# A change to a kernel

A Trainium2 kernel in Tile for eight cores. Each change is traced through the code before it is run; then its result is given, and at the end why.

## The inputs

From the reference program:

~~~python
D_MODEL = 2048
BATCH = 1
SEQ = 256
DEPTH = 1
D_FF = 5632
GLA_HEADS = 4
GLA_DK = 128
GLA_DV = 256
GLA_CHUNK = 64
GLA_GATE_RANK = 16
GLA_GATE_NORMALIZER = 16.0
MOBA_HEADS = 8
MOBA_HEAD_DIM = 128
MOBA_BLOCK = 256
MOBA_TOPK = 3
MOBA_QUERY_CHUNK = 16
ALIBI_MAX_BIAS = 8.0
NORM_EPS = 1e-6
GLA_QK_WIDTH = GLA_HEADS * GLA_DK
GLA_V_WIDTH = GLA_HEADS * GLA_DV
MOBA_WIDTH = MOBA_HEADS * MOBA_HEAD_DIM
MIX_WIDTH = GLA_V_WIDTH + MOBA_WIDTH
IN_SIZES = (GLA_QK_WIDTH, GLA_QK_WIDTH, GLA_V_WIDTH, GLA_V_WIDTH, GLA_GATE_RANK, MOBA_WIDTH, MOBA_WIDTH, MOBA_WIDTH)
IN_WIDTH = 2 * GLA_QK_WIDTH + 2 * GLA_V_WIDTH + GLA_GATE_RANK + 3 * MOBA_WIDTH
kernel_name = "hybrid_gla_moba_macaron_layer"
_drawn_inputs = setup_float32
def setup_float32(seed: int = 0) -> dict:
    key = jax.random.key(0)
    ks = jax.random.split(key, 18)
    L = DEPTH
    def normal(k, shape, fan_in):
        return jax.random.normal(k, shape, jnp.float32) * (fan_in ** -0.5)
    def gain(k, shape):
        return 1.0 + 0.05 * jax.random.normal(k, shape, jnp.float32)
    return {
        "x": jax.random.normal(ks[0], (BATCH, SEQ, D_MODEL), jnp.float32),
        "ffn1_pre_norm": gain(ks[1], (L, D_MODEL)),
        "ffn1_w_gate": normal(ks[2], (L, D_MODEL, D_FF), D_MODEL),
        "ffn1_w_up": normal(ks[3], (L, D_MODEL, D_FF), D_MODEL),
        "ffn1_w_down": normal(ks[4], (L, D_FF, D_MODEL), D_FF),
        "ffn1_post_norm": gain(ks[5], (L, D_MODEL)),
        "mix_pre_norm": gain(ks[6], (L, D_MODEL)),
        "w_in": normal(ks[7], (L, D_MODEL, IN_WIDTH), D_MODEL),
        "gla_w_decay_up": normal(ks[8], (L, GLA_GATE_RANK, GLA_QK_WIDTH), GLA_GATE_RANK),
        "gla_b_decay": 0.05 * jax.random.normal(ks[9], (L, GLA_QK_WIDTH), jnp.float32),
        "gla_out_norm": gain(ks[10], (L, GLA_DV)),
        "w_out": normal(ks[11], (L, MIX_WIDTH, D_MODEL), MIX_WIDTH),
        "mix_post_norm": gain(ks[12], (L, D_MODEL)),
        "ffn2_pre_norm": gain(ks[13], (L, D_MODEL)),
        "ffn2_w_gate": normal(ks[14], (L, D_MODEL, D_FF), D_MODEL),
        "ffn2_w_up": normal(ks[15], (L, D_MODEL, D_FF), D_MODEL),
        "ffn2_w_down": normal(ks[16], (L, D_FF, D_MODEL), D_FF),
        "ffn2_post_norm": gain(ks[17], (L, D_MODEL)),
    }
def setup_float32(seed=0):
    import zlib
    import numpy as np
    out = dict(_drawn_inputs(seed))
    spreads = {}
    factors = {'gla_b_decay': 4.357, 'ffn2_post_norm': 3.577}
    for name, (base, spread) in spreads.items():
        noise = np.random.default_rng([zlib.crc32(name.encode()), seed]).standard_normal(out[name].shape)
        drawn = base * np.exp(spread * noise) if base else spread * noise
        out[name] = jnp.asarray(drawn.astype(out[name].dtype))
    for name, factor in factors.items():
        out[name] = (out[name] * factor).astype(out[name].dtype)
    return out
def setup_inputs():
    return {k: jnp.asarray(v).astype(jnp.bfloat16) for k, v in setup_float32(0).items()}
~~~

## The kernel

This version passes the check below.

~~~python
import contextlib
from collections import deque
import ml_dtypes
import numpy as np
import concourse.bass as bass
from concourse import mybir
from concourse.libnrt import PhysicalAddress
from concourse.replica_groups import get_dma_mask_from_physical, logical_to_physical_core_id
C8 = ("core_a", "core_b", "hbm")
BF = mybir.dt.bfloat16
F32 = mybir.dt.float32
AF = mybir.ActivationFunctionType
ALU = mybir.AluOpType
AX = mybir.AxisListType
GROUPS = [list(range(8))]
D = 2048
FF = 704
EPS = 1e-6
def input_shard_spec():
    return {
        "ffn1_w_gate": (None, None, C8),
        "ffn1_w_up": (None, None, C8),
        "ffn1_w_down": (None, C8, None),
        "ffn2_w_gate": (None, None, C8),
        "ffn2_w_up": (None, None, C8),
        "ffn2_w_down": (None, C8, None),
        "gla_w_decay_up": (None, None, ("core_a", "core_b")),
        "gla_b_decay": (None, ("core_a", "core_b")),
        "gla_out_norm": (None, "hbm"),
    }
def const_tables():
    t = np.arange(128)
    s = np.arange(256)
    da = np.where(t[:, None] >= s[None, :128], s[None, :128] - t[:, None], -1e30)
    db = np.where(t[:, None] + 128 >= s[None, :], s[None, :] - t[:, None] - 128, -1e30)
    f32 = np.concatenate(
        [
            da,
            db,
            (t[:, None] <= t[None, :]) / 16.0,
            (t[:, None] <= t[None, :]) * 1.0,
            (t[:, None] // 8 == t[None, :] // 8) * 1.0,
        ],
        axis=1,
    ).astype(np.float32)
    small = np.concatenate(
        [np.eye(128), (t[:, None] % 16 == np.arange(16)[None, :]) * 1.0], axis=1
    ).astype(ml_dtypes.bfloat16)
    core = np.zeros((8, 128, 16), np.float32)
    for c in range(8):
        core[c, :, 0] = 2.0 ** (-(c + 1))
        core[c, :, 1] = 128.0 ** -0.5 if c % 2 == 0 else 1.0
        core[c, :, 8 + 2 * (c // 2)] = 1.0
        core[c, :, 8 + 2 * (c // 2) + 1] = 1.0
    return f32, small, core.reshape(8 * 128, 16)
def kernel(tc, ins, outs):
    nc = tc.nc
    f32_np, small_np, core_np = const_tables()
    ftab = nc.inline_tensor(f32_np, name="ftab")
    stab = nc.inline_tensor(small_np, name="stab")
    ctab = nc.inline_tensor(core_np, name="ctab")
    pid = nc.sync.partition_id()
    vpid = nc.vector.partition_id()
    spid = nc.scalar.partition_id()
    out2d = outs[0][0]
    with contextlib.ExitStack() as es:
        nc.scalar.preload_act_table_set("natural_log_exp_and_others")
        cp = es.enter_context(tc.sbuf_pool(name="const", bufs=1))
        wp = es.enter_context(tc.sbuf_pool(name="weights", bufs=1))
        sp = es.enter_context(tc.sbuf_pool(name="acts", bufs=1))
        tp = es.enter_context(tc.sbuf_pool(name="tmp", bufs=2))
        pgu = es.enter_context(tc.psum_pool(name="pgu", bufs=2))
        pdn = es.enter_context(tc.psum_pool(name="pdn", bufs=4))
        psm = es.enter_context(tc.psum_pool(name="psm", bufs=2))
        xsb = sp.tile([128, 2, D], BF, name="xsb")
        xin = ins["x"][0].rearrange("(h p) d -> p h d", p=128)
        nc.sync.dma_start(out=xsb[:, 0, :], in_=xin[:, 0, :])
        small = cp.tile([128, 144], BF, name="small")
        nc.scalar.dma_start(out=small[:], in_=stab[:, :])
        idb = small[:, 0:128]
        sel = small[:, 128:144]
        norms_bf = cp.tile([128, 6, 16], BF, name="norms_bf")
        NORMS = ["ffn1_pre_norm", "ffn1_post_norm", "mix_pre_norm", "mix_post_norm", "ffn2_pre_norm", "ffn2_post_norm"]
        nc.scalar.dma_start(out=norms_bf[:, 0, :], in_=ins[NORMS[0]][0].rearrange("(p k) -> p k", p=128))
        nc.sync.dma_start(out=xsb[:, 1, :], in_=xin[:, 1, :])
        fcon = cp.tile([128, f32_np.shape[1]], F32, name="fcon")
        DA = fcon[:, 0:128]
        DB = fcon[:, 128:384]
        UT = fcon[:, 384:512]
        CM = fcon[:, 512:640]
        TM = fcon[:, 640:768]
        ccon = cp.tile([128, 16], F32, name="ccon")
        pending = deque()
        last = [None]
        clock = [0.0]
        dma_t = [36.5]
        hold = [0]
        popped = [0]
        sent = [None, None]
        def start(us, out, in_, now):
            if now:
                nc.sync.dma_start(out=out, in_=in_)
            else:
                pending.append((us, out, in_))
        def flush(n):
            for _ in range(n):
                us, out, in_ = pending.popleft()
                popped[0] += 1
                nc.sync.dma_start(out=out, in_=in_)
        def after(inst, other, why):
            tc.add_manual_dep(
                inst.ins,
                other.ins.name,
                mybir.DependencyInfo(mybir.DependencyClass.Sync, mybir.DependencyReason.DATA),
                reason=why,
            )
        def pop():
            us, out, in_ = pending.popleft()
            popped[0] += 1
            d = nc.sync.dma_start(out=out, in_=in_)
            after(d, last[0], "pace")
            if sent[0] is not None:
                after(d, sent[0], "queue")
            sent[0], sent[1] = sent[1], d
            dma_t[0] = max(dma_t[0], clock[0]) + us
        def pump():
            while pending and hold[0] == 0 and dma_t[0] < clock[0] + 1.0:
                pop()
        def need(left):
            while len(pending) > left:
                pop()
        def need_win():
            while pending and popped[0] < tail:
                pop()
        def load_ffn(pre, now):
            g3 = ins[pre + "_w_gate"][0].rearrange("(p k) n -> p k n", p=128)
            u3 = ins[pre + "_w_up"][0].rearrange("(p k) n -> p k n", p=128)
            wd = ins[pre + "_w_down"][0]
            tx = wp.tile([128, 16, 768], BF, name="tx")
            ty = wp.tile([128, 16, 640], BF, name="ty")
            for a, b in ((0, 8), (8, 16)):
                start(2.0, tx[:, a:b, 0:320], g3[:, a:b, 0:320], now)
            for a, b in ((0, 8), (8, 16)):
                start(1.6, ty[:, a:b, 0:256], u3[:, a:b, 0:256], now)
            for a in range(0, 16, 4):
                start(1.2, ty[:, a : a + 4, 256:640], g3[:, a : a + 4, 320:704], now)
                start(1.4, tx[:, a : a + 4, 320:768], u3[:, a : a + 4, 256:704], now)
            wds = []
            for c in range(5):
                w = wp.tile([128, D], BF, name=f"wd{c}")
                r0 = c * 128 + (64 if c >= 2 else 0)
                start(1.6, w[:], wd[r0 : r0 + 128, :], now)
                wds.append(w)
            w = wp.tile([128, 1024], BF, name="wd5")
            start(0.4, w[0:64, :], wd[256:320, 0:1024], now)
            start(0.4, w[64:128, :], wd[256:320, 1024:2048], now)
            wds.append(w)
            return tx, ty, wds
        W1 = load_ffn("ffn1", True)
        for i in range(1, 6):
            nc.sync.dma_start(out=norms_bf[:, i, :], in_=ins[NORMS[i]][0].rearrange("(p k) -> p k", p=128))
        nc.sync.dma_start(out=fcon[:], in_=ftab[:, :])
        nc.sync.dma_start(out=ccon[:], in_=ctab[bass.ds(pid * 128, 128), :])
        SLOPE = ccon[:, 0:1]
        PSC = ccon[:, 1:2]
        PMASK = ccon[:, 8:16]
        wdb = cp.tile([32, 128], BF, name="wdb")
        nc.sync.dma_start(out=wdb[0:16, :], in_=ins["gla_w_decay_up"][0])
        nc.sync.dma_start(out=wdb[16:17, :], in_=ins["gla_b_decay"][:, :])
        gnb = cp.tile([128, 128], BF, name="gnb")
        nc.sync.dma_start(out=gnb[:], in_=ins["gla_out_norm"][0:1, :].to_broadcast([128, 128]))
        w_in = ins["w_in"][0]
        win = wp.tile([128, 16, 784], BF, name="win")
        wo = wp.tile([128, 2, D], BF, name="wo")
        hd = pid // 2
        par = pid % 2
        def load_win(us, dst, off, n, a, b):
            src = w_in[:, off : off + n] if isinstance(off, int) else w_in[:, bass.ds(off, n)]
            start(us, win[:, a:b, dst : dst + n], src.rearrange("(p k) n -> p k n", p=128)[:, a:b, :], False)
        WT2, WF1, WT1, WF2 = 0, 144, 272, 528
        load_win(0.5, 128, 3072, 16, 0, 16)
        for a in (0, 8):
            load_win(1.5, 0, pid * 128 + 5136, 128, a, a + 8)
        for a in (0, 8):
            load_win(1.5, WF1, par * 512 + hd * 128, 128, a, a + 8)
        for a in (0, 8):
            load_win(1.6, WT1, par * 1024 + hd * 256 + 1024, 256, a, a + 8)
        for a in (0, 8):
            load_win(1.6, WF2, par * 1024 + hd * 256 + 3088, 256, a, a + 8)
        flush(4)
        wtok_bf = cp.tile([128, 3, 256], BF, name="wtok_bf")
        for i, nm in enumerate(NORMS[1::2]):
            nc.sync.dma_start(
                out=wtok_bf[:, i, :],
                in_=ins[nm][0].rearrange("(j c) -> j c", c=256).unsqueeze(0).to_broadcast([16, 8, 256]),
            )
        xtok = cp.tile([128, 2, 256], BF, name="xtok")
        for h in range(2):
            nc.sync.dma_start(
                out=xtok[:, h, :],
                in_=ins["x"][0, bass.ds(pid * 16 + h * 128, 16), :].rearrange("t (j c) -> (t j) c", c=256),
            )
        tail = len(pending)
        start(1.6, wo[:, 0, :], ins["w_out"][0, bass.ds(pid * 128, 128), :], False)
        start(1.6, wo[:, 1, :], ins["w_out"][0, bass.ds(pid * 128 + 1024, 128), :], False)
        onesf = cp.tile([128, 128], F32, name="onesf")
        nc.gpsimd.memset(onesf[:], 1.0)
        epst = cp.tile([128, 1], F32, name="epst")
        nc.gpsimd.memset(epst[:], EPS)
        lnh = cp.tile([128, 1], F32, name="lnh")
        nc.gpsimd.memset(lnh[:], float(np.log(0.5)))
        def rsqrt(out, in_, n, mul=1.0):
            nc.scalar.activation(out, in_, AF.Ln, bias=epst[:], scale=1.0 / n)
            nc.scalar.activation(out, out, AF.Exp, scale=-0.5, bias=0.0 if mul == 1.0 else lnh[:])
        nw = cp.tile([128, 6, 16], F32, name="nw")
        nc.scalar.copy(nw[:, 0, :], norms_bf[:, 0, :])
        def nwb(i):
            return nw[:, i, :].unsqueeze(2).to_broadcast([128, 16, 16])
        class PE:
            @staticmethod
            def matmul(*a, **kw):
                last[0] = nc.tensor.matmul(*a, **kw)
            @staticmethod
            def transpose(*a, **kw):
                last[0] = nc.tensor.transpose(*a, **kw)
        done = {}
        streams = []
        def spawn(prio, gen):
            streams.append([prio, 0.0, None, gen])
            streams.sort(key=lambda e: e[0])
        def run():
            while streams:
                pump()
                best = None
                for e in streams:
                    if e[2] is not None:
                        if e[2] not in done:
                            continue
                        e[1], e[2] = max(e[1], done[e[2]]), None
                    if e[1] <= clock[0]:
                        best = e
                        break
                if best is None:
                    clock[0] = min(e[1] for e in streams if e[2] is None)
                    continue
                try:
                    kind, val = next(best[3])
                except StopIteration:
                    streams.remove(best)
                    continue
                if kind == "c":
                    clock[0] += val
                elif kind == "w":
                    best[1] = clock[0] + val
                else:
                    best[2] = val
        xT = sp.tile([128, 16, 256], BF, name="xT")
        selq = cp.tile([128, 8, 128], BF, name="selq")
        nc.gpsimd.memset(selq[:], 0.0)
        for j in range(8):
            nc.gpsimd.tensor_copy(selq[:, j, j::8], sel)
        htok = [xtok[:, h, :] for h in range(2)]
        hres = [sp.tile([128, 16, 16], F32, name=f"hres{h}") for h in range(2)]
        rbc1 = sp.tile([128, 256], F32, name="rbc1")
        rcol1 = [sp.tile([128, 1], F32, name=f"rcol1_{h}") for h in range(2)]
        def startup():
            ssqs = []
            yield ("w", 3.9)
            for h in range(2):
                for g in range(4):
                    if h == 0 or g >= 2:
                        pt = pdn.tile([128, 4, 128], BF, name="dn")
                    else:
                        pt = psm.tile([128, 4, 128], BF, name="sm")
                    for k in range(4):
                        PE.transpose(pt[:, k, :], xsb[:, h, g * 4 + k :: 16], idb)
                    c = h * 128
                    if (h, g) in ((0, 1), (1, 1), (1, 3)):
                        for k in range(4):
                            nc.scalar.mul(xT[:, g * 4 + k, c : c + 128], pt[:, k, :], nw[:, 0, g * 4 + k : g * 4 + k + 1])
                        nc.scalar.copy(hres[h][:, g * 4 : g * 4 + 4, :], pt[:, :, bass.ds(spid * 16, 16)])
                    else:
                        nc.vector.tensor_tensor(
                            xT[:, g * 4 : g * 4 + 4, c : c + 128],
                            pt[:],
                            nw[:, 0, g * 4 : g * 4 + 4].unsqueeze(2).to_broadcast([128, 4, 128]),
                            op=ALU.mult,
                        )
                        nc.vector.tensor_copy(hres[h][:, g * 4 : g * 4 + 4, :], pt[:, :, bass.ds(vpid * 16, 16)])
                    yield ("c", 0.45)
            done["xT"] = clock[0] + 1.0
            for h in range(2):
                ssq = tp.tile([128, 1], F32, name="xssq")
                junk = tp.tile([128, D], BF, name="src")
                nc.scalar.activation(junk[:], xsb[:, h, :], AF.Square, accum_out=ssq[:])
                ssqs.append(ssq)
            for h in range(2):
                rsqrt(rcol1[h][:], ssqs[h][:], D)
            yield ("w", 4.0)
            for h in range(2):
                dg = tp.tile([128, 128], F32, name="dg")
                nc.vector.tensor_scalar(dg[:], idb, ssqs[h][:], None, op0=ALU.mult)
                pb = psm.tile([128, 128], F32, name="sm")
                PE.matmul(pb[:], lhsT=onesf[:], rhs=dg[:], start=True, stop=True)
                rsqrt(rbc1[:, h * 128 : h * 128 + 128], pb[:], D)
                yield ("c", 0.3)
            for i, sc in enumerate([1.0, 0.5, 1.0, 1.0, 1.0, 0.5]):
                if i:
                    nc.scalar.mul(nw[:, i, :], norms_bf[:, i, :], sc)
            nc.scalar.copy(gnw[:], gnb[:])
            done["rbc1"] = clock[0]
        def gu_weight(W, b, which, k):
            tx, ty, _ = W
            if b == 5:
                return tx[:, k, 256:384]
            if b < 2:
                return (tx if which == 0 else ty)[:, k, b * 128 : b * 128 + 128]
            if which == 0:
                return ty[:, k, b * 128 : b * 128 + 128]
            return tx[:, k, 128 + b * 128 : 256 + b * 128]
        def gu_evac(p, b, n, rbc, aT, col):
            if b < 5:
                g, u, m = p[:, 0, :], p[:, 1, :], 128
            else:
                g, u, m = p[0:64, 0, :], p[64:128, 0, :], 64
            t1 = tp.tile([128, n], F32, name="t1")
            nc.vector.tensor_tensor(t1[0:m, :], g, rbc[0:m, :], op=ALU.mult)
            gm = tp.tile([128, n], F32, name="gm")
            nc.vector.tensor_tensor(gm[0:m, :], t1[0:m, :], u, op=ALU.mult)
            e = tp.tile([128, n], F32, name="e")
            nc.scalar.activation(e[0:m, :], t1[0:m, :], AF.Exp, scale=-1.0)
            nc.vector.tensor_scalar(e[0:m, :], e[0:m, :], 1.0, None, op0=ALU.add)
            nc.vector.reciprocal(e[0:m, :], e[0:m, :])
            nc.vector.tensor_tensor(aT[0:m, b, col : col + n], gm[0:m, :], e[0:m, :], op=ALU.mult)
            if b == 5:
                nc.vector.tensor_tensor(aT[64:128, b, col : col + n], gm[0:m, :], e[0:m, :], op=ALU.mult)
        def gu_block(W, b, rhs, n, rbc, aT, col):
            p = pgu.tile([128, 2, n], F32, name="gu")
            for which in range(2 if b < 5 else 1):
                for k in range(16):
                    PE.matmul(p[:, which, :], lhsT=gu_weight(W, b, which, k), rhs=rhs(k), start=k == 0, stop=k == 15)
                yield ("c", 16 * n / 1950.0)
            gu_evac(p, b, n, rbc(), aT, col)
        def down(W, aT, col, rcol, src, early=0):
            wds = W[2]
            ps = [pdn.tile([128, 512], F32, name="dn") for _ in range(4)]
            def mm(c, i):
                PE.matmul(
                    ps[i][:], lhsT=aT[:, c, col : col + 128], rhs=wds[c][:, i * 512 : i * 512 + 512], start=c == 0, stop=False
                )
            for c in range(early):
                for i in range(4):
                    mm(c, i)
                yield ("c", 4 * 512 / 1950.0)
            for j in range(2):
                for c in range(early, 5):
                    mm(c, j)
                    mm(c, j + 2)
                    yield ("c", 2 * 512 / 1950.0)
                for i in (j, j + 2):
                    r0 = 64 * (i // 2)
                    PE.matmul(
                        ps[i][:],
                        lhsT=aT[r0 : r0 + 64, 5, col : col + 128],
                        rhs=wds[5][r0 : r0 + 64, j * 512 : j * 512 + 512],
                        start=False,
                        stop=True,
                    )
                nc.vector.tensor_scalar(src[:, j * 512 : j * 512 + 512], ps[j][:], rcol[:], None, op0=ALU.mult)
                nc.scalar.activation(src[:, j * 512 + 1024 : j * 512 + 1536], ps[j + 2][:], AF.Copy, scale=rcol[:])
                yield ("c", 0.35)
        nex = [0]
        def exchange_rs(src):
            nex[0] += 1
            rv = sp.tile([128, D], BF, name="rv", bufs=2)
            with tc.collective(replica_groups=GROUPS, shared_outs=[rv[:]], sems=1, stream=f"rs{nex[0]}") as cc:
                inc = cc.remote_dma_broadcast_einops(
                    rv[:], src[:], remote_sem=cc.sems[0], rearrange="R (S a) c -> S (R a) c"
                )
                cc.wait_inc(cc.sems[0], inc, acquire=[rv[:]])
            return rv
        def exchange_ag(pay, n, h):
            nex[0] += 1
            ag = sp.tile([128, 8, n], F32, name=f"ag_h{h}")
            with tc.collective(replica_groups=GROUPS, shared_outs=[ag[:]], sems=1, stream=f"ag{nex[0]}") as cc:
                inc = cc.remote_dma_broadcast_einops(ag[:], pay, remote_sem=cc.sems[0], repeat="R p c -> S p R c")
                cc.wait_inc(cc.sems[0], inc, acquire=[ag[:]])
            return ag
        def colsum(dst, sq):
            nc.vector.tensor_reduce(dst, sq.rearrange("p k a -> p a k"), axis=AX.X, op=ALU.add)
        def token_norm(rv, h, i, out):
            pr = psm.tile([128, 256], F32, name="sm")
            for j in range(8):
                PE.matmul(pr[:], lhsT=selq[:, j, :], rhs=rv[:, j * 256 : j * 256 + 256], start=j == 0, stop=j == 7)
            yield ("c", 1.05)
            sq = tp.tile([128, 256], F32, name="sq")
            cs = tp.tile([128, 1], F32, name="cst")
            nc.scalar.activation(sq[:], pr[:], AF.Square, accum_out=cs[:])
            fw = tp.tile([128, 256], F32, name="fw")
            nc.vector.tensor_tensor(fw[:], pr[:], wtok_bf[:, i, :], op=ALU.mult)
            yield ("w", 0.6)
            pn = psm.tile([128, 1], F32, name="sm")
            PE.matmul(pn[:], lhsT=TM, rhs=cs[:], start=True, stop=True)
            r = tp.tile([128, 1], F32, name="rt")
            rsqrt(r[:], pn[:], D, 1.0 if i == 1 else 0.5)
            nc.vector.scalar_tensor_tensor(out, fw[:], r[:], htok[h], op0=ALU.mult, op1=ALU.add)
        def keep_tokens(rv, h, i):
            ht = sp.tile([128, 256], F32, name=f"htok{h}", bufs=2)
            yield from token_norm(rv, h, i, ht[:])
            htok[h] = ht[:]
        def reduce_norm(src, h, ipost, ipre, key, res):
            rv = exchange_rs(src)
            yield ("w", 3.3)
            if ipre is None:
                pay = tp.tile([128, 128], F32, name="payf")
                yield from token_norm(rv, h, 2, pay[:].bitcast(BF))
                yield ("w", 1.0)
                res[h] = exchange_ag(pay[:], 128, h)
                done[key] = clock[0] + 3.0
                return
            hr = hres[h]
            pr = psm.tile([128, 16, 16], F32, name="sm")
            for k in range(16):
                PE.matmul(pr[:, k, :], lhsT=rv[:, k::16], rhs=sel, start=True, stop=True)
            yield ("c", 0.95)
            sq = tp.tile([128, 16, 16], F32, name="sq")
            nc.scalar.activation(sq[:], pr[:], AF.Square)
            cs = tp.tile([128, 16], F32, name="cs")
            colsum(cs[:], sq[:])
            fw = tp.tile([128, 16, 16], F32, name="fw")
            nc.vector.tensor_tensor(fw[:], pr[:], nwb(ipost), op=ALU.mult)
            yield ("w", 1.0)
            pn = psm.tile([128, 16], F32, name="sm")
            PE.matmul(pn[:], lhsT=onesf[:], rhs=cs[:], start=True, stop=True)
            r = tp.tile([128, 16], F32, name="r")
            rsqrt(r[:], pn[:], D)
            nc.vector.tensor_tensor(fw[:], fw[:], r[:].unsqueeze(1).to_broadcast([128, 16, 16]), op=ALU.mult)
            nc.vector.tensor_tensor(hr[:], fw[:], hr[:], op=ALU.add)
            pay = tp.tile([128, 16, 9], F32, name="pay")
            pv = pay[:].rearrange("p a k -> p (a k)")
            pb = pv.bitcast(BF).rearrange("p (a k) -> p k a", k=18)
            sq2 = tp.tile([128, 16, 16], F32, name="sq")
            nc.scalar.activation(sq2[:], hr[:], AF.Square)
            nc.vector.tensor_tensor(pb[:, 0:16, :], hr[:], nwb(ipre), op=ALU.mult)
            colsum(pay[:, :, 8], sq2[:])
            yield ("w", 1.8)
            res[h] = exchange_ag(pv, 144, h)
            done[key] = clock[0] + 3.0
            yield from keep_tokens(rv, h, ipost // 2)
        def stats(ag):
            sst = tp.tile([128, 128], F32, name="sst")
            nc.vector.tensor_copy(sst[:], ag[:].rearrange("p r c -> p (r c)")[:, 8::9])
            flat = sst[:]
            p1 = psm.tile([128, 128], F32, name="sm")
            PE.matmul(p1[:], lhsT=onesf[:], rhs=flat, start=True, stop=True)
            rbc = tp.tile([128, 128], F32, name="rbc")
            rsqrt(rbc[:], p1[:], D)
            p2 = psm.tile([128, 1], F32, name="sm")
            PE.matmul(p2[:], lhsT=flat, rhs=onesf[:, 0:1], start=True, stop=True)
            rcol = tp.tile([128, 1], F32, name="rcol")
            rsqrt(rcol[:], p2[:], D)
            return rbc, rcol
        def ag_rhs(ag):
            v = ag[:].rearrange("p r c -> p (r c)").bitcast(BF)
            return lambda k: v[:, k::18]
        aT = sp.tile([128, 6, 256], BF, name="aT")
        NB2 = 3
        ag1 = [None, None]
        ag2 = [None, None]
        agf = [None, None]
        def ffn1():
            yield ("until", "xT")
            ps = [pgu.tile([128, 2, 256], F32, name="gu") for _ in range(2)]
            for which in range(2):
                for b, k0, k1 in ((0, 0, 8), (1, 0, 8), (0, 8, 16), (1, 8, 16)) if which == 0 else ((0, 0, 16), (1, 0, 16)):
                    for k in range(k0, k1):
                        PE.matmul(
                            ps[b][:, which, :],
                            lhsT=gu_weight(W1, b, which, k),
                            rhs=xT[:, k, :],
                            start=k == 0,
                            stop=k == 15,
                        )
                    yield ("c", (k1 - k0) * 0.131)
                    if which == 1:
                        if b == 0:
                            yield ("until", "rbc1")
                        gu_evac(ps[b], b, 256, rbc1[:], aT, 0)
            for b in range(2, NB2):
                yield from gu_block(W1, b, lambda k: xT[:, k, :], 256, lambda: rbc1[:], aT, 0)
            for h in range(2):
                c = h * 128
                for b in range(NB2, 6):
                    yield from gu_block(
                        W1, b, lambda k: xT[:, k, c : c + 128], 128, lambda: rbc1[:, c : c + 128], aT, c
                    )
                src = tp.tile([128, D], BF, name="src")
                yield from down(W1, aT, c, rcol1[h], src, early=4 if h == 0 else 0)
                spawn(1 + h, reduce_norm(src, h, 1, 2, f"ag1_{h}", ag1))
            W2[0] = load_ffn("ffn2", False)
        glrT = sp.tile([32, 2, 128], BF, name="glrT")
        nc.gpsimd.memset(glrT[:], 1.0)
        ATm = sp.tile([128, 3, 128], BF, name="ATm")
        nc.gpsimd.memset(ATm[:], 0.0)
        gnw = cp.tile([128, 128], F32, name="gnw")
        gv = [sp.tile([128, 128], BF, name=f"gv{h}") for h in range(2)]
        mv = [sp.tile([128, 128], BF, name=f"mv{h}") for h in range(2)]
        mkT = sp.tile([128, 256], BF, name="mkT")
        kxA = sp.tile([128, 128], BF, name="kxA")
        oTs = [sp.tile([128, 2, 128], BF, name=f"oT{h}") for h in range(2)]
        sc = 128.0 ** -0.5
        def fblock(rhs, o):
            p = pgu.tile([128, 128], F32, name="gu")
            for k in range(16):
                PE.matmul(p[:], lhsT=win[:, k, o : o + 128], rhs=rhs(k), start=k == 0, stop=k == 15)
            return p
        vpar = vpid % 2
        W2 = [None]
        def pair_exchange(h, which, snd, n):
            rcv = sp.tile([128, n], BF, name=f"rcv{which}{h}")
            with tc.collective(replica_groups=GROUPS, shared_outs=[rcv[:]], sems=1, stream=f"pair{which}{h}") as cc:
                for arm in tc.SwitchCoreId([mybir.EngineType.Pool], n=128):
                    here = arm.pa.phys
                    there = logical_to_physical_core_id(arm.logical ^ 1, arm.node_id_4, trn_type="TRN2")
                    pa = PhysicalAddress.from_phys(there)
                    cc.remote_dma(
                        rcv[:],
                        snd[:],
                        remote_sem=cc.sems[0],
                        pid=pa.pnc,
                        routing_id=arm.pa.rid,
                        dma_engine_mask=get_dma_mask_from_physical(here, there),
                    )
                cc.wait_inc(cc.sems[0], 16, acquire=[rcv[:]])
            return rcv
        def mixer(h):
            yield ("until", f"ag1_{h}")
            ag = ag1[h]
            rhs = ag_rhs(ag)
            if h == 0:
                need_win()
            ysb = tp.tile([128, 2, 3, 128], BF, name="ysb")
            snd = tp.tile([128, 3, 128], BF, name="snd")
            pt2 = pdn.tile([128, 144], F32, name="dn")
            for k in range(16):
                PE.matmul(pt2[:], lhsT=rhs(k), rhs=win[:, k, WT2 : WT2 + 144], start=k == 0, stop=k == 15)
            rbc, rcol = stats(ag)
            yield ("c", 1.6)
            glr = tp.tile([128, 16], BF, name="glr")
            nc.vector.tensor_scalar(glr[:], pt2[:, 128:144], rcol[:], None, op0=ALU.mult)
            gt = {}
            spawn(3 + h, gla(h, glr, gt))
            nc.vector.tensor_scalar(mv[h][:], pt2[:, 0:128], rcol[:], None, op0=ALU.mult)
            pf1 = fblock(rhs, WF1)
            nc.vector.scalar_tensor_tensor(snd[:, 0, :], pf1[:], PSC, rbc[:], op0=ALU.mult, op1=ALU.mult)
            yield ("c", 1.05)
            pt1 = pdn.tile([128, 2, 128], F32, name="dn")
            for k in range(16):
                PE.matmul(
                    pt1[:].rearrange("p a b -> p (a b)"),
                    lhsT=rhs(k),
                    rhs=win[:, k, WT1 : WT1 + 256],
                    start=k == 0,
                    stop=k == 15,
                )
            nc.vector.tensor_scalar(snd[:, 1, :], pt1[:, bass.ds(1 - vpar, 1), :], rcol[:], None, op0=ALU.mult)
            rcv1 = pair_exchange(h, "a", snd[:, 0:2, :].rearrange("p a b -> p (a b)"), 256)
            nc.vector.tensor_scalar(ysb[:, bass.ds(vpar, 1), 1, :], pt1[:, bass.ds(vpar, 1), :], rcol[:], None, op0=ALU.mult)
            nc.vector.tensor_copy(ysb[:, bass.ds(vpar, 1), 0, :], snd[:, 0, :])
            yield ("c", 2.1)
            spawn(3 + h, gla_in(h, gt, ysb, rcv1))
            pf2 = pgu.tile([128, 2, 128], F32, name="gu")
            for i in range(2):
                for k in range(16):
                    PE.matmul(
                        pf2[:, i, :],
                        lhsT=win[:, k, WF2 + i * 128 : WF2 + i * 128 + 128],
                        rhs=rhs(k),
                        start=k == 0,
                        stop=k == 15,
                    )
            nc.vector.scalar_tensor_tensor(
                snd[:, 2, :], pf2[:, bass.ds(1 - vpar, 1), :], PSC, rbc[:], op0=ALU.mult, op1=ALU.mult
            )
            rcv2 = pair_exchange(h, "b", snd[:, 2, :], 128)
            nc.vector.scalar_tensor_tensor(
                ysb[:, bass.ds(vpar, 1), 2, :], pf2[:, bass.ds(vpar, 1), :], PSC, rbc[:], op0=ALU.mult, op1=ALU.mult
            )
            yield ("c", 2.1)
            spawn(5 + h, moba(h, ysb, rcv2))
            yield ("until", f"moba{h}")
            yield ("until", f"gla{h}")
            oT = oTs[h]
            src = tp.tile([128, D], BF, name="src")
            for j in range(4):
                p = pdn.tile([128, 512], F32, name="dn")
                for i in (1, 0):
                    PE.matmul(
                        p[:], lhsT=oT[:, i, :], rhs=wo[:, i, j * 512 : j * 512 + 512], start=i == 1, stop=i == 0
                    )
                if j % 2 == 0:
                    nc.vector.tensor_copy(src[:, j * 512 : j * 512 + 512], p[:])
                else:
                    nc.scalar.copy(src[:, j * 512 : j * 512 + 512], p[:])
                yield ("c", 0.52)
            spawn(1 + h, reduce_norm(src, h, 3, 4, f"ag2_{h}", ag2))
        def gla_in(h, gt, ysb, rcv):
            yield ("w", 1.3)
            nc.vector.tensor_copy(ysb[:, bass.ds(1 - vpar, 1), 0:2, :].rearrange("p o a b -> p (o a b)"), rcv[:])
            gt["qs"], gt["ks"] = ysb[:, 0, 0, :], ysb[:, 1, 0, :]
            done[f"qk{h}"] = clock[0] + 0.2
            yield ("w", 0.3)
            nc.scalar.copy(gv[h][:], ysb[:, 0, 1, :])
            gsrc = ysb[:, 1, 1, :]
            ge = tp.tile([128, 128], F32, name="ge")
            nc.scalar.activation(ge[:], gsrc, AF.Exp, scale=-1.0)
            nc.vector.tensor_scalar(ge[:], ge[:], 1.0, None, op0=ALU.add)
            nc.vector.reciprocal(ge[:], ge[:])
            gw = tp.tile([128, 128], F32, name="gw")
            nc.vector.tensor_tensor(gw[:], gsrc, gnw[:], op=ALU.mult)
            nc.vector.tensor_tensor(gw[:], gw[:], ge[:], op=ALU.mult)
            gt["gw"] = gw
        def gla(h, glr, gt):
            yield ("w", 0.3)
            pg = psm.tile([16, 128], BF, name="sm")
            PE.transpose(pg[:], glr[:], idb)
            nc.vector.tensor_copy(glrT[0:16, h, :], pg[:])
            yield ("w", 0.5)
            pz = psm.tile([128, 128], F32, name="sm")
            PE.matmul(pz[:], lhsT=glrT[0:17, h, :], rhs=wdb[0:17, :], start=True, stop=True)
            az = tp.tile([128, 128], F32, name="az")
            nc.scalar.activation(az[:], pz[:], AF.Abs)
            nc.scalar.activation(az[:], az[:], AF.Exp, scale=-1.0)
            nc.scalar.activation(az[:], az[:], AF.Ln, bias=1.0)
            la = tp.tile([128, 128], F32, name="la")
            nc.vector.scalar_tensor_tensor(la[:], pz[:], 0.0, az[:], op0=ALU.min, op1=ALU.subtract)
            yield ("w", 1.8)
            pG = psm.tile([128, 128], F32, name="sm")
            PE.matmul(pG[:], lhsT=la[:], rhs=UT, start=True, stop=True)
            G = tp.tile([128, 128], F32, name="G")
            nc.vector.tensor_copy(G[:], pG[:])
            nG = tp.tile([128, 2], F32, name="nG")
            nc.vector.tensor_scalar(nG[:], G[:, 31:128:64], -1.0, None, op0=ALU.mult)
            eq = tp.tile([128, 128], F32, name="eq")
            ek = tp.tile([128, 192], F32, name="ek")
            ex = tp.tile([128, 128], F32, name="ex")
            for c in range(2):
                nc.scalar.activation(eq[:, c * 64 : c * 64 + 64], G[:, c * 64 : c * 64 + 64], AF.Exp, bias=nG[:, c : c + 1])
            nc.scalar.activation(ek[:, 0:64], G[:, 0:64], AF.Exp, bias=G[:, 31:32], scale=-1.0)
            nc.scalar.activation(ek[:, 64:192], G[:], AF.Exp, bias=G[:, 95:96], scale=-1.0)
            if h == 0:
                nc.scalar.activation(ex[:], G[:], AF.Exp, bias=G[:, 127:128], scale=-1.0)
            else:
                nc.scalar.activation(ex[:], G[:], AF.Exp)
            yield ("w", 2.0)
            yield ("until", f"qk{h}")
            qs, ks = gt["qs"], gt["ks"]
            qe = tp.tile([128, 128], BF, name="qe")
            nc.vector.tensor_tensor(qe[:], qs, eq[:], op=ALU.mult)
            kd = tp.tile([128, 192], BF, name="kd")
            nc.vector.tensor_tensor(kd[:, 0:64], gt["ks"][:, 0:64], ek[:, 0:64], op=ALU.mult)
            nc.vector.tensor_tensor(kd[:, 64:192], ks, ek[:, 64:192], op=ALU.mult)
            qx = tp.tile([128, 128], BF, name="qx")
            if h == 0:
                nc.vector.tensor_tensor(kxA[:], ks, ex[:], op=ALU.mult)
            else:
                nc.vector.tensor_tensor(qx[:], qs, ex[:], op=ALU.mult)
            yield ("w", 0.9)
            pA = psm.tile([128, 128], F32, name="sm")
            PE.matmul(pA[0:64, 0:64], lhsT=kd[:, 0:64], rhs=qe[:, 0:64], start=True, stop=True)
            PE.matmul(pA[:, 64:128], lhsT=kd[:, 64:192], rhs=qe[:, 64:128], start=True, stop=True)
            nc.vector.tensor_tensor(ATm[0:64, h, 0:64], pA[0:64, 0:64], CM[0:64, 0:64], op=ALU.mult)
            nc.vector.tensor_tensor(ATm[:, h, 64:128], pA[:, 64:128], CM[:, 64:128], op=ALU.mult)
            if h == 1:
                pX = psm.tile([128, 128], F32, name="sm")
                PE.matmul(pX[:], lhsT=kxA[:], rhs=qx[:], start=True, stop=True)
                nc.scalar.copy(ATm[:, 2, :], pX[:])
            yield ("c", 0.2)
            yield ("w", 0.8)
            po = psm.tile([128, 128], F32, name="sm")
            if h == 0:
                PE.matmul(po[:], lhsT=ATm[:, 0, :], rhs=gv[0][:], start=True, stop=True)
            else:
                PE.matmul(po[:], lhsT=ATm[:, 2, :], rhs=gv[0][:], start=True, stop=False)
                PE.matmul(po[:], lhsT=ATm[:, 1, :], rhs=gv[1][:], start=False, stop=True)
            osq = tp.tile([128, 128], F32, name="osq")
            oss = tp.tile([128, 1], F32, name="oss")
            nc.scalar.activation(osq[:], po[:], AF.Square, accum_out=oss[:])
            osb = tp.tile([128, 128], F32, name="osb")
            nc.vector.tensor_tensor(osb[:], po[:], gt["gw"][:], op=ALU.mult)
            t8 = sp.tile([128, 8], F32, name=f"t8_{h}")
            with tc.collective(replica_groups=GROUPS, shared_outs=[t8[:]], sems=1, stream=f"t8_{h}") as cc:
                inc = cc.remote_dma_broadcast_einops(t8[:], oss[:], remote_sem=cc.sems[0], repeat="R p c -> S p (R c)")
                cc.wait_inc(cc.sems[0], inc, acquire=[t8[:]])
            yield ("w", 4.0)
            pr8 = tp.tile([128, 8], F32, name="pr8")
            prs = tp.tile([128, 1], F32, name="prs")
            nc.vector.scalar_tensor_tensor(pr8[:], t8[:], 1.0, PMASK, op0=ALU.mult, op1=ALU.mult, accum_out=prs[:])
            rr = tp.tile([128, 1], F32, name="rr")
            rsqrt(rr[:], prs[:], 256)
            og = tp.tile([128, 128], BF, name="og")
            nc.vector.tensor_scalar(og[:], osb[:], rr[:], None, op0=ALU.mult)
            yield ("w", 0.5)
            poT = psm.tile([128, 128], BF, name="sm")
            PE.transpose(poT[:], og[:], idb)
            nc.vector.tensor_copy(oTs[h][:, 0, :], poT[:])
            done[f"gla{h}"] = clock[0] + 0.4
        def moba(h, ysb, rcv):
            yield ("w", 1.6)
            nc.vector.tensor_copy(ysb[:, bass.ds(1 - vpar, 1), 2, :], rcv[:])
            mq = ysb[:, 0, 2, :]
            nc.vector.tensor_copy(mkT[:, h * 128 : h * 128 + 128], ysb[:, 1, 2, :])
            yield ("w", 0.5)
            ns = 128 * (h + 1)
            pS = pdn.tile([128, 256], F32, name="dn")
            PE.matmul(pS[:, 0:ns], lhsT=mq, rhs=mkT[:, 0:ns], start=True, stop=True)
            L = tp.tile([128, 256], F32, name="L")
            nc.vector.scalar_tensor_tensor(
                L[:, 0:ns], DA if h == 0 else DB, SLOPE, pS[:, 0:ns], op0=ALU.mult, op1=ALU.add
            )
            nmx = tp.tile([128, 1], F32, name="nmx")
            nc.vector.tensor_reduce(nmx[:], L[:, 0:ns], axis=AX.X, op=ALU.max, negate=True)
            P = tp.tile([128, 256], F32, name="P")
            psu = tp.tile([128, 1], F32, name="psu")
            nc.scalar.activation(P[:, 0:ns], L[:, 0:ns], AF.Exp, bias=nmx[:], accum_out=psu[:])
            rsu = tp.tile([128, 1], F32, name="rsu")
            nc.vector.reciprocal(rsu[:], psu[:])
            Pb = tp.tile([128, 256], BF, name="Pb")
            nc.vector.tensor_scalar(Pb[:, 0:ns], P[:, 0:ns], rsu[:], None, op0=ALU.mult)
            yield ("w", 2.0)
            pPT = pdn.tile([128, 2, 128], BF, name="dn")
            for i in range(h + 1):
                PE.transpose(pPT[:, i, :], Pb[:, i * 128 : i * 128 + 128], idb)
            PT = tp.tile([128, 2, 128], BF, name="PT")
            nc.vector.tensor_copy(PT[:, 0 : h + 1, :], pPT[:, 0 : h + 1, :])
            yield ("w", 0.5)
            pom = pdn.tile([128, 128], F32, name="dn")
            for i in range(h + 1):
                PE.matmul(pom[:], lhsT=mv[i][:], rhs=PT[:, i, :], start=i == 0, stop=i == h)
            nc.scalar.copy(oTs[h][:, 1, :], pom[:])
            done[f"moba{h}"] = clock[0] + 0.4
        aT2 = sp.tile([128, 6, 256], BF, name="aT")
        def ffn2(h):
            yield ("until", f"ag2_{h}")
            if h == 0:
                need(0)
            ag = ag2[h]
            rbc, rcol = stats(ag)
            yield ("c", 0.4)
            for b in range(6):
                yield from gu_block(W2[0], b, ag_rhs(ag), 128, lambda: rbc[:], aT2, h * 128)
            src = tp.tile([128, D], BF, name="src")
            yield from down(W2[0], aT2, h * 128, rcol, src)
            spawn(1 + h, reduce_norm(src, h, 5, None, f"agf_{h}", agf))
            yield ("until", f"agf_{h}")
            nc.sync.dma_start(
                out=out2d[h * 128 : h * 128 + 128, :].rearrange("(r t) (j c) -> (t j) r c", t=16, c=256),
                in_=agf[h][:].bitcast(BF),
            )
        spawn(0, startup())
        spawn(10, ffn1())
        spawn(11, mixer(0))
        spawn(12, mixer(1))
        spawn(13, ffn2(0))
        spawn(14, ffn2(1))
        if True:
            run()
~~~

## The check

Each version is built for the chip and then run in the instruction-level simulator with its race detector on. The run must end, and the outputs must be finite and agree with the reference within bounds. A version can fail by a data race, a semaphore race, a deadlock, NaN or inf, wrong values, a read of memory that it has not written, or a refusal by the build. The simulator fills memory that was never written with NaN and refuses most reads of bytes that still belong to an earlier tile. Tile gives a tile its slot at its first write; tiles of one tag take their slots in the order in which the code first writes them, while other ready work may be reordered; a deadlock over slots is found when the kernel is built.

## Change 1, to the kernel above

~~~diff
--- before.py
+++ after.py
@@ -159,16 +159,7 @@
         W1 = load_ffn("ffn1", True)
         for i in range(1, 6):
             nc.sync.dma_start(out=norms_bf[:, i, :], in_=ins[NORMS[i]][0].rearrange("(p k) -> p k", p=128))
-        nc.sync.dma_start(out=fcon[:], in_=ftab[:, :])
-        nc.sync.dma_start(out=ccon[:], in_=ctab[bass.ds(pid * 128, 128), :])
-        SLOPE = ccon[:, 0:1]
-        PSC = ccon[:, 1:2]
-        PMASK = ccon[:, 8:16]
-        wdb = cp.tile([32, 128], BF, name="wdb")
-        nc.sync.dma_start(out=wdb[0:16, :], in_=ins["gla_w_decay_up"][0])
-        nc.sync.dma_start(out=wdb[16:17, :], in_=ins["gla_b_decay"][:, :])
         gnb = cp.tile([128, 128], BF, name="gnb")
-        nc.sync.dma_start(out=gnb[:], in_=ins["gla_out_norm"][0:1, :].to_broadcast([128, 128]))
         w_in = ins["w_in"][0]
         win = wp.tile([128, 16, 784], BF, name="win")
         wo = wp.tile([128, 2, D], BF, name="wo")
@@ -178,6 +169,30 @@
             src = w_in[:, off : off + n] if isinstance(off, int) else w_in[:, bass.ds(off, n)]
             start(us, win[:, a:b, dst : dst + n], src.rearrange("(p k) n -> p k n", p=128)[:, a:b, :], False)
         WT2, WF1, WT1, WF2 = 0, 144, 272, 528
+        start(0.06, ccon[:], ctab[bass.ds(pid * 128, 128), :], False)
+        wdb = cp.tile([32, 128], BF, name="wdb")
+        start(0.02, wdb[0:16, :], ins["gla_w_decay_up"][0], False)
+        start(0.02, wdb[16:17, :], ins["gla_b_decay"][:, :], False)
+        start(0.18, gnb[:], ins["gla_out_norm"][0:1, :].to_broadcast([128, 128]), False)
+        wtok_bf = cp.tile([128, 3, 256], BF, name="wtok_bf")
+        xtok = cp.tile([128, 2, 256], BF, name="xtok")
+        load_consts = (
+            [(0.96, fcon[:], ftab[:, :])]
+            + [
+                (0.2, wtok_bf[:, i, :], ins[nm][0].rearrange("(j c) -> j c", c=256).unsqueeze(0).to_broadcast([16, 8, 256]))
+                for i, nm in enumerate(NORMS[1::2])
+            ]
+            + [
+                (
+                    0.2,
+                    xtok[:, h, :],
+                    ins["x"][0, bass.ds(pid * 16 + h * 128, 16), :].rearrange("t (j c) -> (t j) c", c=256),
+                )
+                for h in range(2)
+            ]
+        )
+        SLOPE = ccon[:, 0:1]
+        PSC = ccon[:, 1:2]
         load_win(0.5, 128, 3072, 16, 0, 16)
         for a in (0, 8):
             load_win(1.5, 0, pid * 128 + 5136, 128, a, a + 8)
@@ -185,22 +200,11 @@
             load_win(1.5, WF1, par * 512 + hd * 128, 128, a, a + 8)
         for a in (0, 8):
             load_win(1.6, WT1, par * 1024 + hd * 256 + 1024, 256, a, a + 8)
+        pending.extend(load_consts)
         for a in (0, 8):
             load_win(1.6, WF2, par * 1024 + hd * 256 + 3088, 256, a, a + 8)
-        flush(4)
-        wtok_bf = cp.tile([128, 3, 256], BF, name="wtok_bf")
-        for i, nm in enumerate(NORMS[1::2]):
-            nc.sync.dma_start(
-                out=wtok_bf[:, i, :],
-                in_=ins[nm][0].rearrange("(j c) -> j c", c=256).unsqueeze(0).to_broadcast([16, 8, 256]),
-            )
-        xtok = cp.tile([128, 2, 256], BF, name="xtok")
-        for h in range(2):
-            nc.sync.dma_start(
-                out=xtok[:, h, :],
-                in_=ins["x"][0, bass.ds(pid * 16 + h * 128, 16), :].rearrange("t (j c) -> (t j) c", c=256),
-            )
         tail = len(pending)
+        flush(6)
         start(1.6, wo[:, 0, :], ins["w_out"][0, bass.ds(pid * 128, 128), :], False)
         start(1.6, wo[:, 1, :], ins["w_out"][0, bass.ds(pid * 128 + 1024, 128), :], False)
         onesf = cp.tile([128, 128], F32, name="onesf")
@@ -329,8 +333,8 @@
             nc.vector.tensor_tensor(gm[0:m, :], t1[0:m, :], u, op=ALU.mult)
             e = tp.tile([128, n], F32, name="e")
             nc.scalar.activation(e[0:m, :], t1[0:m, :], AF.Exp, scale=-1.0)
-            nc.vector.tensor_scalar(e[0:m, :], e[0:m, :], 1.0, None, op0=ALU.add)
-            nc.vector.reciprocal(e[0:m, :], e[0:m, :])
+            nc.scalar.activation(e[0:m, :], e[0:m, :], AF.Ln, bias=1.0)
+            nc.scalar.activation(e[0:m, :], e[0:m, :], AF.Exp, scale=-1.0)
             nc.vector.tensor_tensor(aT[0:m, b, col : col + n], gm[0:m, :], e[0:m, :], op=ALU.mult)
             if b == 5:
                 nc.vector.tensor_tensor(aT[64:128, b, col : col + n], gm[0:m, :], e[0:m, :], op=ALU.mult)
@@ -516,8 +520,8 @@
             return p
         vpar = vpid % 2
         W2 = [None]
-        def pair_exchange(h, which, snd, n):
-            rcv = sp.tile([128, n], BF, name=f"rcv{which}{h}")
+        def pair_exchange(h, which, snd, n, dt=BF):
+            rcv = sp.tile([128, n], dt, name=f"rcv{which}{h}")
             with tc.collective(replica_groups=GROUPS, shared_outs=[rcv[:]], sems=1, stream=f"pair{which}{h}") as cc:
                 for arm in tc.SwitchCoreId([mybir.EngineType.Pool], n=128):
                     here = arm.pa.phys
@@ -525,13 +529,13 @@
                     pa = PhysicalAddress.from_phys(there)
                     cc.remote_dma(
                         rcv[:],
-                        snd[:],
+                        snd,
                         remote_sem=cc.sems[0],
                         pid=pa.pnc,
                         routing_id=arm.pa.rid,
                         dma_engine_mask=get_dma_mask_from_physical(here, there),
                     )
-                cc.wait_inc(cc.sems[0], 16, acquire=[rcv[:]])
+                cc.wait_inc(cc.sems[0], 16, acquire=[rcv[:]], expected_ns=2200)
             return rcv
         def mixer(h):
             yield ("until", f"ag1_{h}")
@@ -614,8 +618,8 @@
             gsrc = ysb[:, 1, 1, :]
             ge = tp.tile([128, 128], F32, name="ge")
             nc.scalar.activation(ge[:], gsrc, AF.Exp, scale=-1.0)
-            nc.vector.tensor_scalar(ge[:], ge[:], 1.0, None, op0=ALU.add)
-            nc.vector.reciprocal(ge[:], ge[:])
+            nc.scalar.activation(ge[:], ge[:], AF.Ln, bias=1.0)
+            nc.scalar.activation(ge[:], ge[:], AF.Exp, scale=-1.0)
             gw = tp.tile([128, 128], F32, name="gw")
             nc.vector.tensor_tensor(gw[:], gsrc, gnw[:], op=ALU.mult)
             nc.vector.tensor_tensor(gw[:], gw[:], ge[:], op=ALU.mult)
@@ -688,14 +692,10 @@
             nc.scalar.activation(osq[:], po[:], AF.Square, accum_out=oss[:])
             osb = tp.tile([128, 128], F32, name="osb")
             nc.vector.tensor_tensor(osb[:], po[:], gt["gw"][:], op=ALU.mult)
-            t8 = sp.tile([128, 8], F32, name=f"t8_{h}")
-            with tc.collective(replica_groups=GROUPS, shared_outs=[t8[:]], sems=1, stream=f"t8_{h}") as cc:
-                inc = cc.remote_dma_broadcast_einops(t8[:], oss[:], remote_sem=cc.sems[0], repeat="R p c -> S p (R c)")
-                cc.wait_inc(cc.sems[0], inc, acquire=[t8[:]])
-            yield ("w", 4.0)
-            pr8 = tp.tile([128, 8], F32, name="pr8")
+            ors = pair_exchange(h, "s", oss[:], 1, F32)
+            yield ("w", 2.8)
             prs = tp.tile([128, 1], F32, name="prs")
-            nc.vector.scalar_tensor_tensor(pr8[:], t8[:], 1.0, PMASK, op0=ALU.mult, op1=ALU.mult, accum_out=prs[:])
+            nc.vector.tensor_tensor(prs[:], ors[:], oss[:], op=ALU.add)
             rr = tp.tile([128, 1], F32, name="rr")
             rsqrt(rr[:], prs[:], 256)
             og = tp.tile([128, 128], BF, name="og")
~~~

### Trace

1. The diff in order.
   - Hunk 1 removes the direct `nc.sync.dma_start` calls for `fcon`, `ccon`, `wdb` and `gnb`, and drops `PMASK`.
   - Hunk 2 queues `ccon`, `wdb` (two) and `gnb` with `start(..., False)`. It declares `wtok_bf` and `xtok`, and builds `load_consts` (`fcon`, three `wtok_bf` rows, two `xtok` halves).
   - Hunk 3 extends `pending` with `load_consts` between the WT1 and WF2 loads, takes `tail` before the flush, and makes it `flush(6)`.
   - Hunks 4 and 6 replace add and reciprocal by Ln and Exp on ScalarE for `e` and `ge`.
   - Hunk 5 gives `pair_exchange` a dtype, passes `snd` without `[:]`, and adds `expected_ns`.
   - Hunk 7 replaces the eight-core `t8` broadcast by a pair exchange of `oss`, then a VectorE add.

2. `pending`, by index: 0 `ccon`, 1-2 `wdb`, 3 `gnb`, 4 the 16-column win load, 5-6 WT2, 7-8 WF1, 9-10 WT1, 11 `fcon`, 12-14 `wtok_bf`, 15-16 `xtok`, 17-18 WF2. So `tail` is 19; `wo` is appended later as 19-20, and ffn2 after that. `popped` counts flushed entries too, so `need_win` with `popped[0] < tail` drains exactly 0 to 18. The former pairing (`tail` 5 after a flush of 4) drained less; the new count is the consistent one.

3. Is `gnb` written before `nc.scalar.copy(gnw[:], gnb[:])` in `startup`? `flush(6)` issues indices 0 to 5, `gnb` among them, before `run()`. `ccon` and both pieces of `wdb` are covered by the same flush, so `PSC`, `SLOPE` and `wdb[0:17, :]` have writers ahead of their reads.

4. Who writes `fcon`, `wtok_bf` and `xtok` before their first read? Their transfers now exist only once `pump` or `need_win` pops them. The first reader need not be the mixer: `reduce_norm` for ffn1 ends in `yield from keep_tokens(rv, h, ipost // 2)`, whose `token_norm` reads `wtok_bf[:, 0, :]`, then `TM` (a slice of `fcon`), then `htok[h]` (a slice of `xtok`). The clock must be run.

5. Clock of `run`. Startup waits to 3.9 and spends 8 × 0.45, reaching 7.5, so `done["xT"]` is 8.5 and startup resumes from 11.5. ffn1 starts at 8.5: three passes of 1.048 reach 11.644. Startup's two 0.3 steps reach 12.244, and the fourth pass 13.292. Two up passes of 2.096 reach 17.484. Block 2 costs 4.201, reaching 21.685. For h=0, blocks 3 and 4 cost 2.101 each and block 5 costs 1.050: 26.936. `down` with `early=4` costs 4.201, then 2 × (0.525 + 0.35): 32.888. There `reduce_norm` 0 is spawned.

6. ffn1 first runs on to its next yield, 33.938. `reduce_norm` then starts and waits 3.3, until 37.238. ffn1 passes 34.988, 36.039, 37.089 and 38.139. `reduce_norm` runs, adding 0.95 to reach 39.089, and waits 1.0 until 40.089. ffn1's `down(1)` steps reach 39.615 and 40.140. `reduce_norm` then waits 1.8 until 41.940. ffn1 passes 40.665, 41.190, 41.715 and 42.065. At 42.065 `reduce_norm` sends its gather, sets `done["ag1_0"]` to 45.065 and enters `keep_tokens` at once. Its eight matmuls cost 1.05, so the `wtok_bf` read is traced at 43.115.

7. What has `pump` popped by 43.115? Its condition is `dma_t[0] < clock[0] + 1.0`, starting from 36.5.
   - Index 6 goes at 36.039, leaving 38.0.
   - Index 7 goes at 37.089, leaving 39.5.
   - Index 8 goes at 39.089, leaving 41.0.
   - Index 9 goes at 40.140, leaving 42.6.
   - Index 10 goes at 41.715, leaving 44.2.
   - At 43.115 the limit is 44.115, below 44.2, so even index 11 stays queued.

   Index 12, the row being read, also needs `fcon`'s 0.96 to go first: 45.16 against 44.115, about a microsecond short, so rounding does not decide it.

8. Does `need_win` rescue it? It sits in `mixer(0)` after `yield ("until", "ag1_0")`, and 45.065 lies after 43.115. `need(0)` is later still. Nothing else pops. So `nc.vector.tensor_tensor(fw[:], pr[:], wtok_bf[:, i, :], op=ALU.mult)` is emitted with no write of `wtok_bf` before it in the program; the later DMA could only be ordered after the read.

9. The remainder of that token step: `fcon` goes at 43.640 (44.2 < 44.640), leaving 45.16. At 44.165, `wtok_bf` row 0 goes, and `token_norm` resumes there to read `TM`, which is written by then. It also reads `htok[0]`, i.e. `xtok` index 15, still queued behind two rows: a second unwritten read.

10. Arithmetic of hunks 4 and 6: exp(-ln(1 + e)) equals 1/(1 + e). Both functions live in `natural_log_exp_and_others`; the Trainium skill's ScalarE page says that set holds both, so the replacement gives the same sigmoid. Ranges `0:m` are kept.

11. Hunk 7: the former mask selected cores 2(c//2) and 2(c//2)+1, which is the pair c and c^1, so `ors + oss` equals the masked sum. `ors` is F32 [128, 1], matching `oss[:]`; `rcvs0` and `rcvs1` are fresh names, and `cc.wait_inc(..., 16, acquire=[rcv[:]])` stands between arrival and the add. All callers pass access patterns, so dropping `[:]` on `snd` changes nothing. `oss` is sent by DMA and read by VectorE, two reads of one tile; its two slots serve h=0 and h=1 separately.

12. Weighing: the exchange and sigmoid edits hold. The queued constants do not: the trace order is fixed by the clock in the Python code, so the unwritten `wtok_bf` read occurs on every build, followed by `xtok`. That points to a read of never-written memory, met as a refusal of the read or as NaN from the fill; the former is named first.

Verdict before the run: it reads memory that it has not written, or goes out of bounds (chance of passing: 5 in 100).

### Result

The version read memory that it had not written, or went out of bounds.

~~~text
concourse.bass_interp.WorkerFailure: Worker process crashed during simulation: 1 (exit code 1), 2 (exit code 1), 3 (exit code 1), 4 (exit code 1), 5 (exit code 1), 6 (exit code 1), 7 (exit code 1), 8 (exit code 1)
Worker 1 raised RuntimeError: Attempt to read data for sbuf tensor wtok_bf_167 (id: 23) accessed memory that's uninitialized
(The other workers' errors are in this exception's `raised`, and on stderr.)
~~~

## Trying a fix

Steps 4 to 8 found this: `wtok_bf_167` in Worker 1's message is the `wtok_bf` tile, read at 43.115 before index 12 is popped. Draining to `tail` on entering `keep_tokens` also covers step 9's `xtok` and the `TM` slice of `fcon`.

~~~diff
--- before.py
+++ after.py
@@ -410,4 +410,5 @@
             nc.vector.scalar_tensor_tensor(out, fw[:], r[:], htok[h], op0=ALU.mult, op1=ALU.add)
         def keep_tokens(rv, h, i):
+            need_win()
             ht = sp.tile([128, 256], F32, name=f"htok{h}", bufs=2)
             yield from token_norm(rv, h, i, ht[:])
~~~

At 42.065 `need_win()` emits indices 11 to 18 before `token_norm` reads anything, whatever the clock says. `CM`, `DA` and `DB` are read later. The transfers wait only on a matmul already issued and on earlier transfers, so no cycle appears, and no space is added. The remaining risk is a hidden fault in the `oss` pair exchange, which the first run may not have reached; its dtype, count and slots look right. Chance of passing: 88 in 100.

The patched version passed the check.

The run confirms that draining ahead of `token_norm` removes the unwritten reads and exposes no further fault; the patched version was not run on a chip. It cures the fault. It gives up the clock's pacing of indices 11 to 18 (each transfer still waits for the last matmul traced and for the popped transfer two before it), although the WF2 loads, 17 and 18, are not read there. Draining only until `popped[0]` is 17 would leave those two to `pump` and to the `need_win()` in `mixer(0)`. The `oss` exchange passed with the rest; no run tested that hunk alone.

## Why change 1 failed

The rule is the checker's, given in the task's check: a read of memory that was never written fails. Tile can order a read only behind a write already emitted in the program, so a queued transfer protects nothing until it is popped. The earlier passing kernel had no such gap, because it issued these transfers directly before `run()`.

On a chip the values would be wrong too (not run): nothing loads the weights before the multiply, so the code gives arbitrary residual tokens there.

The trace in hindsight. The verdict was right. Steps 4 to 8 decided it, and their clock recounts. Step 9's second unwritten read recounts too: index 15 is still queued at 44.165, and the patched version drains it with the same call.

One slip, in step 1: "Hunk 5 gives `pair_exchange` a dtype, passes `snd` without `[:]`, and adds `expected_ns`" merges two printed hunks. The diff has eight, so the trace's hunks 6 and 7 are the seventh and eighth printed. The patched version keeps the sigmoid and pair-exchange edits and passes, which is consistent with steps 10 and 11 in the simulator.

To carry over. When direct loads are moved into a paced queue, find the earliest traced reader of each buffer, in every generator, and run the pacing clock to it; a drain call that is traced after that reader does not cover it.
